# A change to a kernel

A Trainium2 kernel in raw Bass. Each change is traced through the code before it is run; then its result is given, and at the end why.

## The inputs

From the reference program:

~~~python
D_MODEL = 1024
BATCH = 1
SEQ = 256
DEPTH = 2
GRID_W = 64
CTX_LEN = 256
RET_HEADS = 4
RET_QK_HEAD = 128
RET_V_HEAD = 256
RET_QK_WIDTH = RET_HEADS * RET_QK_HEAD
RET_V_WIDTH = RET_HEADS * RET_V_HEAD
CONV_WIDTH = 1024
CONV_TAPS = 3
D_FF = 2816
CHUNK = 128
N_MOD = 9
ROPE_BASE = 10000.0
NORM_EPS = 1e-6
IN_SECTIONS = (RET_QK_WIDTH, RET_V_WIDTH, RET_QK_WIDTH, RET_V_WIDTH, CONV_WIDTH, CONV_WIDTH, CONV_WIDTH, D_MODEL, D_MODEL)
IN_WIDTH = 2 * RET_QK_WIDTH + 2 * RET_V_WIDTH + 3 * CONV_WIDTH + 2 * D_MODEL
KV_WIDTH = RET_QK_WIDTH + RET_V_WIDTH
kernel_name = "hybrid_retention_shortconv_macaron_dit"
_drawn_inputs = setup_inputs
def setup_inputs(seed: int = 0) -> dict:
    key = jax.random.key(seed)
    ks = jax.random.split(key, 20)
    def nrm(k, shape, scale=1.0):
        return jax.random.normal(k, shape, jnp.float32) * scale
    base_decay = jnp.log1p(-jnp.power(2.0, -5.0 - jnp.arange(RET_HEADS, dtype=jnp.float32)))
    return {
        "x": nrm(ks[0], (BATCH, SEQ, D_MODEL)),
        "c": nrm(ks[1], (BATCH, D_MODEL)),
        "ctx": nrm(ks[2], (BATCH, CTX_LEN, D_MODEL)),
        "c_ctx": nrm(ks[3], (D_MODEL,)),
        "norm_w": 1.0 + nrm(ks[4], (DEPTH, 3, D_MODEL), 0.05),
        "w_mod": nrm(ks[5], (DEPTH, D_MODEL, N_MOD * D_MODEL), 0.3 * D_MODEL ** -0.5),
        "b_mod": nrm(ks[6], (DEPTH, N_MOD * D_MODEL), 0.02),
        "ffn1_w_up": nrm(ks[7], (DEPTH, D_MODEL, 2 * D_FF), D_MODEL ** -0.5),
        "ffn1_w_down": nrm(ks[8], (DEPTH, D_FF, D_MODEL), D_FF ** -0.5),
        "w_in": nrm(ks[9], (DEPTH, D_MODEL, IN_WIDTH), D_MODEL ** -0.5),
        "ret_log_decay": base_decay[None, None, :] * (1.0 + nrm(ks[10], (DEPTH, 2, RET_HEADS), 0.05)),
        "conv_w": nrm(ks[11], (DEPTH, CONV_TAPS, CONV_WIDTH), CONV_TAPS ** -0.5),
        "w_ret_out": nrm(ks[12], (DEPTH, RET_V_WIDTH, D_MODEL), RET_V_WIDTH ** -0.5),
        "w_conv_out": nrm(ks[13], (DEPTH, CONV_WIDTH, D_MODEL), CONV_WIDTH ** -0.5),
        "w_out": nrm(ks[14], (DEPTH, D_MODEL, D_MODEL), D_MODEL ** -0.5),
        "ffn2_w_up": nrm(ks[15], (DEPTH, D_MODEL, 2 * D_FF), D_MODEL ** -0.5),
        "ffn2_w_down": nrm(ks[16], (DEPTH, D_FF, D_MODEL), D_FF ** -0.5),
        "final_norm_w": 1.0 + nrm(ks[17], (D_MODEL,), 0.05),
    }
def setup_inputs(seed=0):
    import zlib
    import numpy as np
    out = dict(_drawn_inputs(seed))
    spreads = {}
    factors = {'c_ctx': 3.007, 'norm_w': 2.982}
    for name, (base, spread) in spreads.items():
        noise = np.random.default_rng([zlib.crc32(name.encode()), seed]).standard_normal(out[name].shape)
        drawn = base * np.exp(spread * noise) if base else spread * noise
        out[name] = __import__('jax').numpy.asarray(drawn.astype(out[name].dtype))
    for name, factor in factors.items():
        out[name] = (out[name] * factor).astype(out[name].dtype)
    return out
~~~

## The kernel

This version passes the check below. Parts that the changes do not touch are left out, as marked.

~~~python
import math
from contextlib import ExitStack
import numpy as np
import concourse.bass as bass
from concourse import mybir
F32 = mybir.dt.float32
F32R = mybir.dt.float32r
ACT = mybir.ActivationFunctionType
ALU = mybir.AluOpType
AXX = mybir.AxisListType.X
P = 128
D = 1024
KT = D // P
NX = 256
NC = 256
DEPTH = 2
# ... lines 17 to 59 left out
HALF = 256
# ... lines 61 to 64 left out
        self.bank, self.use = bank, use
class Stage:
    def __init__(self, kind, layer, T, which=0):
        self.kind, self.layer, self.T, self.which = kind, layer, T, which
        self.segs = T // NX
        self.cols = slice(0, T)
        self.split = 0
# ... lines 72 to 81 left out
    def acc(self, bank):
        self.uses[bank] += 1
        return Acc(bank, self.uses[bank])
# ... lines 85 to 100 left out
def plan():
    p = Plan()
    def stage(kind, layer, T, units, operands=0, which=0):
# ... lines 104 to 108 left out
        if s.wide and kind in ("up", "q", "g", "conv", "gates"):
# ... lines 110 to 121 left out
    for layer in range(DEPTH):
        last = layer == DEPTH - 1
# ... lines 124 to 163 left out
    for at, s in enumerate(p.stages):
        after = p.stages[at + 1] if at + 1 < len(p.stages) else None
# ... lines 166 to 172 left out
        elif s.kind in ("up", "k"):
# ... lines 174 to 207 left out
        elif s.kind == "g":
            for c in range(s.early, s.n):
                s.acc.append(p.acc(c if s.wide else c % 4))
        elif s.kind in ("conv", "gates"):
            s.acc = []
            for c in range(s.n):
                totals(s.u + c, 1)
                s.acc.append(p.acc(c % (8 if s.wide and s.kind == "conv" else 4)))
        elif s.rows:
# ... lines 217 to 219 left out
            if s.kind == "down":
                s.rest_acc = p.acc(0)
            if s.kind == "out":
                after.halves = [p.hn, p.hn + 1]
                p.hn += 2
        elif s.kind in ("down", "out"):
# ... lines 226 to 232 stand in the diff
                    if c == 0:
                        s.acc.append(p.acc(n % 4))
            totals(s.u + (KT - s.split) * pt, s.split * pt)
            order = [(n, None) for n in range(KT - s.split)]
            for h in range(2):
                order += [(n, h) for n in range(KT - s.split, KT)]
# ... lines 239 to 249 stand in the diff
            after.ss_acc = [p.acc(4) for _ in after.halves]
    user, uses = {}, {}
    for s in p.stages:
        rows = s.layer == DEPTH - 1 and s.T == NX
        for c in range(s.n):
            u = s.u + c
            slot = (u + (rows and s.kind in ("up", "down"))) % SLOTS
# ... lines 257 to 262 left out
            elif rows and s.kind == "down" and JF - 8 <= c < JF - 4:
# ... lines 264 to 268 left out
def build(nc, x, c, ctx_in, c_ctx, norm_w, w_mod, b_mod, up1, down1, w_in, log_decay, conv_w,
# ... lines 270 to 282 left out
    Y = place("Y", [P, KT, 2, 512], F32R)
    zone = cursor[0]
    cursor[0] += 98304
    Z = place("Z", [P, JF, 2, 512], F32R, zone)
# ... lines 287 to 302 left out
    M = place("M", [P, KT, 2, 512], F32R, zone + 65536)
    PARTS = place("PARTS", [P, 2, 2, 512], F32, zone + 90112)
# ... lines 305 to 313 left out
    S = place("S", [P, JF, 2, 512], F32, zone)
# ... lines 315 to 320 left out
    SQACC = place("SQACC", [P, 512])
    RB = place("RB", [P, 512])
    CV = place("CV", [P, 512])
# ... lines 324 to 328 left out
    ONES = place("ONES", [P, P])
# ... lines 330 to 341 left out
    with es:
        B = [es.enter_context(nc.psum_tensor(f"bank{i}", [P, 512], F32)) for i in range(8)]
        def sem(name):
            return es.enter_context(nc.semaphore(name))
        raw_landed = [sem(f"raw_landed{s}") for s in range(SLOTS + 5)]
        mod_landed = [sem(f"mod_landed{s}") for s in range(2)]
        drained = [sem(f"drained{b}") for b in range(8)]
        wm_landed = [sem(f"wm_landed{b}") for b in range(16)]
        c_landed, vec_landed, keep_landed, lg_landed, mixc_landed = (
            sem("c_landed"), sem("vec_landed"), sem("keep_landed"), sem("lg_landed"), sem("mixc_landed"))
        x_landed = [sem("x_landed"), sem("ctx_landed")]
        gate_done, half_copied, taken = sem("gate_done"), sem("half_copied"), sem("taken")
        gates_set, gate_rows, final_landed = sem("gates_set"), sem("gate_rows"), sem("final_landed")
        ht_turned, row_done, xrow_done, xsq_done, ssb_done = (
            sem("ht_turned"), sem("row_done"), sem("xrow_done"), sem("xsq_done"), sem("ssb_done"))
# ... lines 357 to 364 stand in the diff
            sem("sq_done"), sem("sqsum_done"), sem("ss_done"), sem("rb_done"))
        y_done, yhi_done, ylo_done, amul_done, gate_set = (
            sem("y_done"), sem("yhi_done"), sem("ylo_done"), sem("amul_done"), sem("gate_set"))
        rot_landed = [sem("k_swapped"), sem("q_swapped")]
        rope_part, rope_done = sem("rope_part"), sem("rope_done")
        kq_hi, kq_lo = sem("kq_hi"), sem("kq_lo")
        v_hi, v_lo, p_hi, p_lo = sem("v_hi"), sem("v_lo"), sem("p_hi"), sem("p_lo")
        exp_done, dec_part, dec_done = sem("exp_done"), sem("dec_part"), sem("dec_done")
        score_done, ov_done, osq_done, osum_done, on_done = (
            sem("score_done"), sem("ov_done"), sem("osq_done"), sem("osum_done"), sem("on_done"))
        hss_done, hrb_done = sem("hss_done"), sem("hrb_done")
        half_row_done, half_scaled, half_base_done = (
            sem("half_row_done"), sem("half_scaled"), sem("half_base_done"))
        mod_step, mod_fin, mod_sum, mods_ready = (
            sem("mod_step"), sem("mod_fin"), sem("mod_sum"), sem("mods_ready"))
        small_set, vec_turned, x_turned = (
            sem("small_set"), sem("vec_turned"), sem("x_turned"))
        c_turned, sc_wide, wm_used, cols_done, mods0_done = (
            sem("c_turned"), sem("sc_wide"), sem("wm_used"), sem("cols_done"), sem("mods0_done"))
        x_summed, ctx_summed, x_rooted, x_inverse, diag_done, rb0_done = (
            sem("x_summed"), sem("ctx_summed"), sem("x_rooted"), sem("x_inverse"), sem("diag_done"), sem("rb0_done"))
        xn_done, full_done, y0_hi, y0_lo = (
            sem("xn_done"), sem("full_done"), sem("y0_hi"), sem("y0_lo"))
        left_done, right_done, out_stored = sem("left_done"), sem("right_done"), sem("out_stored")
# ... lines 389 to 423 left out
        HCOLS = (slice(0, HALF), slice(HALF, 2 * HALF))
        def drain_wait(eng, acc):
            eng.wait_ge(drained[acc.bank], acc.use)
        def bank_wait(eng, acc):
            if acc.use > 1:
                eng.wait_ge(drained[acc.bank], acc.use - 1)
        def prob(part, h, t):
            x, c = ((PXR, PCR), (PXH, PCH), (PXL, PCL))[part]
# ... lines 432 to 434 left out
        def unit_words(u):
            for s in stages:
                if s.u <= u < s.u + s.n:
                    short = s.kind == "down" and not s.rows and (u - s.u) % 3 == 2
                    return (JF - 2 * KT) * P if short else UW
            return UW
        def piece_index(sec, k):
            return KT * (sec - 2) + k
# ... lines 443 to 449 stand in the diff
                slot = pl.slot[u]
                if pl.prior[u] is not None:
                    sp.wait_ge(unit_done, pl.prior[u] + 1)
                dst = raw_weights(u)
                if slot < SLOTS:
                    dst = dst.rearrange("p (k n) -> p k n", k=src.shape[1])
# ... lines 456 to 543 left out
        def _(pe):
            mm = nc.tensor.matmul
# ... lines 546 to 550 left out
            def wide_unit(u, bank, X, cols, operands):
                pe.wait_ge(hi_done, u + 1)
# ... lines 553 to 556 left out
                pe.wait_ge(lo_done, u + 1)
                for k in range(KT):
                    ins = mm(bank[:, 0:HALF], wblock(u, 1, k), X[:, k, 0, cols], start=False, stop=(k == KT - 1))
                ins.then_inc(unit_done, 1)
            def mod_total(u):
                if u in pl.totals:
                    sec = pl.totals[u]
                    bank_wait(pe, pl.total_acc[sec])
                    pe.wait_ge(mod_fin, 8 * (sec - 1))
                    mm(B[5][:, 0:64], CK[:, CK_QS:CK_QS + P], MR[:], start=True, stop=True).then_inc(mod_sum, 1)
            def unit(s, cc, acc, X, k0=0, nk=KT, first=True, end=True, operands=None):
                u = s.u + cc
                mod_total(u)
                if first:
                    bank_wait(pe, acc)
                if s.wide:
                    return wide_unit(u, B[acc.bank], X, s.cols, operands)
                pe.wait_ge(lo_done, u + 1)
                for kk in range(nk):
                    if operands is not None:
                        pe.wait_ge(oplo_done, operands + k0 + kk + 1)
                    ins = block_mm(B[acc.bank][:, 0:s.T], u, kk, X, k0 + kk, s.cols,
                                   first and kk == 0, end and kk == nk - 1)
                ins.then_inc(unit_done, 1)
            def first_products(s, h, cols, k, units):
                y = KT * s.halves[h]
                pe.wait_ge(yhi_done, y + k + 1)
                for cc in units:
                    for part in range(2):
                        mm(B[cc][:, cols], wblock(s.u + cc, part, k), Y[:, k, 0, cols],
                           start=(k == 0 and part == 0), stop=False)
                pe.wait_ge(ylo_done, y + k + 1)
                for cc in units:
                    ins = mm(B[cc][:, cols], wblock(s.u + cc, 0, k), Y[:, k, 1, cols],
                             start=False, stop=(k == KT - 1))
# ... lines 592 to 598 stand in the diff
                pe.wait_ge(lo_done, s.u + 3)
# ... lines 600 to 613 stand in the diff
                into = halves2(B[bank][:])
                mm(into, X[:, k, 0, TCOLS[t]], w[0], start=(k == 0), stop=False)
                mm(into, X[:, k, 0, TCOLS[t]], w[1], start=False, stop=False)
                return mm(into, X[:, k, 1, TCOLS[t]], w[0], start=False, stop=(k == s.n - 1))
            def row_product_half(s, k, t, c, e, X, bank):
                w = [weights(s.u + k, part) for part in range(2)]
                w = [halves2(a[:, 512 * c:512 * c + 512]) if pl.slot[s.u + k] < SLOTS else a[:, c, :, :] for a in w]
                into = halves2(B[bank][:])[:, 0, :]
                mm(into, X[:, k, 0, TCOLS[t]], w[0][:, e, :], start=(e == 1 and k == s.n - 4), stop=False)
                mm(into, X[:, k, 0, TCOLS[t]], w[1][:, e, :], start=False, stop=False)
                return mm(into, X[:, k, 1, TCOLS[t]], w[0][:, e, :], start=False, stop=(k == s.n - 1))
            def last_bank(s, X, operands):
                row_product(s, s.n - 5, 1, 1, X, s.acc[3].bank).then_inc(unit_done, 1)
                bank_wait(pe, s.rest_acc)
                for e, acc in enumerate((s.acc[3], s.rest_acc)):
                    for k in range(s.n - 4, s.n):
                        ins = row_product_half(s, k, 1, 1, e, X, acc.bank)
                        if e == 1:
                            ins.then_inc(unit_done, 1)
                    if e == 0:
                        ins.then_inc(half_row_done, 1)
            def row_stage(s, X, operands, between=None):
                last = s.n - 5
                for k in range(last):
                    pe.wait_ge(lo_done, s.u + k + 1)
                    pe.wait_ge(oplo_done, operands + k + 1)
                    for i in range(4):
                        if k == 0:
                            bank_wait(pe, s.acc[i])
                        ins = row_product(s, k, i // 2, i % 2, X, s.acc[i].bank)
                    ins.then_inc(unit_done, 1)
                for i in range(4):
# ... lines 646 to 648 left out
                    for k in range(last, s.n):
                        if i == 0:
                            pe.wait_ge(lo_done, s.u + k + 1)
                            pe.wait_ge(oplo_done, operands + k + 1)
                        ins = row_product(s, k, i // 2, i % 2, X, s.acc[i].bank)
                        if i == 3:
                            ins.then_inc(unit_done, 1)
# ... lines 656 to 667 left out
            def row_units(s, t, between=None):
                if t == 0:
                    for cc in range(4):
                        bank_wait(pe, s.acc[cc])
                        pe.wait_ge(lo_done, s.u + cc + 1)
                for k in range(KT):
# ... lines 674 to 676 left out
                    for cc in range(4):
                        hi, lo = wblock(s.u + cc, 0, k), wblock(s.u + cc, 1, k)
                        if k:
                            mm(B[cc][:, TCOLS[t]], lo, Y[:, k, 0, TCOLS[t]], start=False, stop=False)
                        ins = mm(halves2(B[cc][:])[:, :, TCOLS[t]], hi, Y[:, k, :, TCOLS[t]],
                                 start=(k == 0), stop=(k == KT - 1))
                        if k == 0:
                            mm(B[cc][:, TCOLS[t]], lo, Y[:, k, 0, TCOLS[t]], start=False, stop=False)
                        if t == 1 and k == KT - 1:
                            ins.then_inc(unit_done, 1)
            def keep_clock(n, bank=6):
                for _ in range(n):
                    mm(B[bank][:, 0:P], ONES[:], ONES[:], start=True, stop=True)
            def sumsq(s, h):
# ... lines 691 to 700 stand in the diff
            ident = CK[:, CK_ID:CK_ID + P]
            pe.wait_ge(c_landed, 32)
            nc.tensor.transpose(B[6][:, 0:2 * KT], CROWS[:], ident[0:2 * KT, 0:2 * KT]).then_inc(c_turned, 1)
            keep_clock(6, 3)
            for s in stages:
                T = s.T
                if s.kind == "ada":
                    up_s = follows(s)
                    def modulation(b):
                        g, sec = b // 4, 1 - b % 4 // 2
                        acc = s.rows[g][sec]
                        if b % 2 == 0:
                            bank_wait(pe, acc)
                        pe.wait_ge(wm_landed[b], 16)
                        for kk in range(4):
                            ins = mm(B[acc.bank][32 * kk:32 * kk + 32, 0:GROUP], SCW[:, 4 * (b % 2) + kk, :],
# ... lines 717 to 719 left out
                    def columns(g, sec):
                        acc = s.cols_acc[g][sec]
                        bank_wait(pe, acc)
# ... lines 723 to 727 left out
                    def first_units(ks, units):
                        for cc in units:
                            if 0 in ks:
                                bank_wait(pe, up_s.acc[cc])
                                pe.wait_ge(lo_done, up_s.u + cc + 1)
                        for k in ks:
# ... lines 734 to 739 left out
                            for cc in units:
                                ins = mm(B[cc][:], HI[cc][:, k * P:(k + 1) * P], Y[:, k, 1, :],
                                         start=False, stop=(k == KT - 1))
                                if k == KT - 1:
                                    ins.then_inc(unit_done, 1)
                    for half in range(2):
                        pe.wait_ge(x_landed[half], 16)
                        for k in range(KT):
                            if half == 0:
                                bank_wait(pe, s.turn[k])
# ... lines 750 to 754 left out
                    bank_wait(pe, s.vec_acc)
# ... lines 756 to 765 left out
                    bank_wait(pe, s.rb_acc)
                    pe.wait_ge(diag_done, 4)
                    mm(B[6][:], ONES[:], DIAG[:], start=True, stop=True).then_inc(rb0_done, 1)
# ... lines 769 to 804 left out
                elif s.kind in ("up", "k"):
                    before = stages[stages.index(s) - 1]
# ... lines 807 to 833 left out
                elif s.kind == "ret":
# ... lines 835 to 842 left out
                    def scores(h):
                        for half in range(2):
                            acc = s.sc[h, half]
                            bank_wait(pe, acc)
# ... lines 847 to 850 left out
                        if not small:
                            bank_wait(pe, s.sc[h, 2])
# ... lines 853 to 856 left out
                    def outputs(h):
# ... lines 858 to 861 left out
                        for e in range(s.nO):
                            pe.wait_ge(p_lo, s.score + s.nP * h + 2 + e)
                            bank_wait(pe, s.pv[h, e])
# ... lines 865 to 874 left out
                    def head_sumsq(h):
                        pe.wait_ge(osum_done, s.hh + h + 1)
                        bank_wait(pe, s.hs[h])
# ... lines 878 to 898 left out
                elif s.kind == "gates":
                    for cc in range(s.n):
                        ready = {2: s.o - 2 * KT, 3: s.o - KT}.get(cc)
                        unit(s, cc, s.acc[cc], (Y, Y, R, C)[cc % 4], operands=ready)
                        if s.wide and cc in (8, 12, 16, 20):
                            i = cc // 4 - 2
                            a = follows(s).ht[i]
                            bank_wait(pe, a)
# ... lines 907 to 915 left out
                elif s.kind in ("down", "out"):
                    X, pt = (Z, 3) if s.kind == "down" else (M, 1)
                    nx = follows(s)
                    for n in range(KT - s.split):
                        for part in range(pt):
                            nk = min(KT, JF - KT * part)
                            ready = s.o - (JF if s.kind == "down" else KT) if n == 0 else None
                            unit(s, n * pt + part, s.acc[n], X, KT * part, nk, part == 0, part == pt - 1, ready)
                    tail = range(s.u + (KT - s.split) * pt, s.u + s.n)
                    for u in tail:
                        mod_total(u)
                    for h, cols in enumerate(HCOLS):
                        bank_wait(pe, s.half_acc[h])
                        for i, u in enumerate(tail):
                            part, to = i % pt, i // pt
                            bank = B[s.half_acc[h].bank][:, to * HALF:(to + 1) * HALF]
                            nk = min(KT, JF - KT * part)
                            if h == 0:
                                pe.wait_ge(lo_done, u + 1)
                            for kk in range(nk):
                                ins = block_mm(bank, u, kk, X, KT * part + kk, cols,
# ... lines 937 to 946 stand in the diff
            split_at = [0]
            def split_upto(u):
                while split_at[0] <= min(u, last_u - 1):
                    v = split_at[0]
                    split_at[0] += 1
                    act.wait_ge(raw_landed[pl.slot[v]], pl.landed[v])
                    A(weights(v, 0), raw_weights(v), ACT.Copy).then_inc(hi_done, 1)
# ... lines 954 to 957 left out
                        act.wait_ge(mod_step, 2 * (i - 1))
                    layer, within = sec // SECTIONS, sec % SECTIONS
                    act.dma_start(MODRAW[i % 2][:], w_mod[layer][k * P:(k + 1) * P, within * UW:(within + 1) * UW]
                                  ).then_inc(mod_landed[i % 2], 16)
            def step(u):
                split_upto(u + LEAD)
# ... lines 964 to 970 stand in the diff
                    dst = SQACC[:, cols]
                elif n == KT - 1:
                    dst = CV[:, cols]
                else:
                    if n > 2:
                        act.wait_ge(sqsum_done, s.add[n - 2, None])
                    dst = TMP[:, n % 2, cols]
                A(dst, H[:, n, cols], ACT.Square).then_inc(sq_done, 1)
            def root(s, h):
                cols, acc = HCOLS[h], s.ss_acc[h]
                act.wait_ge(ss_done, s.halves[h] + 1)
                A(RB[:, cols], B[4][:, 0:HALF], ACT.Sqrt, bias=EPST[:, 0:1], scale=1.0 / D).then_inc(drained[acc.bank], 1)
            def y_hi(s, h, ks):
                cols = HCOLS[h]
                which = 2 * s.which if s.kind == "up" else 1
                shift = MODS[:, SECTIONS * s.layer + 3 * which, h, :]
                for k in ks:
                    act.wait_ge(y_done, KT * s.halves[h] + k + 1)
                    A(Y[:, k, 0, cols], TMP[:, k % 4, cols], ACT.Identity, bias=shift[:, k:k + 1]).then_inc(yhi_done, 1)
            def upper_half(s, cc, dst):
                act.wait_ge(unit_done, s.u + cc + 1)
# ... lines 992 to 998 left out
            def row_square(r, t, c):
# ... lines 1000 to 1003 left out
                A(halves2(CV[:]), xrow(t, c), ACT.Square, accum_out=SS4[:, 2 * t + c:2 * t + c + 1]).then_inc(xsq_done, 1)
# ... lines 1005 to 1017 left out
            def y_rows(s, t, ks):
                for k in ks:
                    act.wait_ge(y_done, KT * s.halves[t] + k + 1)
                    A(Y[:, k, 0, TCOLS[t]], TMP[:, k % 4, 0:P], ACT.Copy).then_inc(yhi_done, 1)
# ... lines 1022 to 1033 left out
            def mix_load(s):
                if s.kind == "k":
                    act.wait_ge(unit_done, s.u)
# ... lines 1037 to 1050 left out
            A(SC[:].rearrange("p c k -> p (c k)"), B[6][:, 0:2 * KT], ACT.Silu).then_inc(drained[6], 1)
# ... lines 1052 to 1058 left out
            for s in stages:
# ... lines 1060 to 1099 left out
                elif s.kind == "up":
                    for cc in range(s.n):
# ... lines 1102 to 1115 left out
                        elif cc % 2 == 0:
                            act.wait_ge(unit_done, s.u + cc + 1)
                            if j > 1:
                                drain_wait(act, s.acc[2 * (j - 2) + 1])
                            A(TMP[:, o % 2, cols], B[s.acc[cc].bank][:, cols], ACT.Silu
                              ).then_inc(drained[s.acc[cc].bank], 1)
# ... lines 1122 to 1127 left out
                elif s.rows and s.kind == "out":
                    nx = follows(s)
# ... lines 1130 to 1147 left out
                elif s.rows:
# ... lines 1149 to 1151 left out
                    for t in range(2):
# ... lines 1153 to 1157 left out
                        else:
                            for e in range(2):
                                act.wait_ge(xrow_done, 8 + e)
                                act.wait_ge(xsq_done, 7 + e)
                                A(CV[:, 0:HALF], xrow(1, 1)[:, e, :], ACT.Square, accum_out=SSQ[:, e:e + 1]).then_inc(xsq_done, 1)
# ... lines 1163 to 1171 left out
                elif s.kind in ("down", "out"):
                    pt = 3 if s.kind == "down" else 1
                    nx = follows(s)
                    for n in range(KT - s.split):
                        for part in range(pt):
                            step(s.u + n * pt + part)
                        square(s, n, None, s.acc[n])
                    tail = KT - s.split
                    for u in range(s.u + tail * pt, s.u + s.n):
                        mod_loads(u)
                    split_upto(nx.u + 2)
# ... lines 1183 to 1195 stand in the diff
                    dst = KTT if s.kind == "k" else QTT
                    for cc in range(4):
                        step(s.u + cc)
                        if s.kind == "q" and cc == 1:
                            swapped(s.layer, 0, KTT, stages[stages.index(s) - 1].acc)
                        if s.wide:
                            upper_half(s, cc, TMP[:, cc, HALF:2 * HALF])
                            continue
                        act.wait_ge(unit_done, s.u + cc + 1)
                        A(dst[:, cc, cols], B[s.acc[cc].bank][:, cols], ACT.Copy, scale=scale
                          ).then_inc(drained[s.acc[cc].bank], 1)
                elif s.kind == "v":
# ... lines 1208 to 1210 left out
                    for cc in range(8):
# ... lines 1212 to 1226 left out
                        if cc % 4 == 3:
                            act.wait_ge(unit_done, s.u + cc + 1)
                            for tt in range(4):
                                b = s.acc[4 * (cc // 4) + tt].bank
                                A(VR[s.layer][cc // 4][:, :, tt, :], B[b][:].rearrange("p (a n) -> p a n", a=2), ACT.Copy
                                  ).then_inc(drained[b], 1)
                        if cc == 4:
                            value_hi(s, 0)
                elif s.kind == "ret":
                    def head_out(h):
                        for e in range(s.nO):
                            act.wait_ge(ov_done, s.ov + s.nO * h + e + 1)
                            A(O[:, 2 * h:2 * h + 2, e * NX:(e + 1) * NX],
                              B[s.pv[h, e].bank][:].rearrange("p (a b) -> p a b", a=2), ACT.Copy
                              ).then_inc(drained[s.pv[h, e].bank], 1)
# ... lines 1242 to 1247 left out
                    def head_root(h):
# ... lines 1249 to 1252 left out
                        A(RB[:, cols], B[b][:, cols], ACT.Sqrt, bias=EPST[:, 0:1], scale=1.0 / DV
                          ).then_inc(drained[b], 1)
# ... lines 1255 to 1325 left out
                elif s.kind == "gates":
                    for cc in range(s.n):
# ... lines 1328 to 1360 left out
                        elif role == 1:
# ... lines 1362 to 1364 left out
                            A(CV[:, cols], B[s.acc[cc].bank][:, cols], ACT.Sigmoid
                              ).then_inc(drained[s.acc[cc].bank], 1)
# ... lines 1367 to 1372 left out
        def _(dve):
# ... lines 1374 to 1376 left out
            def split_upto(u):
                while split_at[0] <= min(u, last_u - 1):
                    v = split_at[0]
                    split_at[0] += 1
                    dve.wait_ge(hi_done, v + 1)
                    V_.tensor_tensor(weights(v, 1), raw_weights(v), weights(v, 0).bitcast(F32), ALU.subtract).then_inc(lo_done, 1)
# ... lines 1383 to 1393 left out
            def mod_reduce(sec):
                dve.wait_ge(mod_step, 2 * KT * (sec - 1))
                for r in range(4):
# ... lines 1397 to 1401 left out
                    V_.tensor_reduce(MR[:, 16 * r:16 * r + 16], MT[:].rearrange("p (b k) -> p b k", k=32),
                                     AXX, ALU.add).then_inc(mod_fin, 1)
            def mod_store(sec):
# ... lines 1405 to 1414 left out
                ins.then_inc(drained[5], 1)
# ... lines 1416 to 1432 left out
            def add_square(s, n, h=None):
                cols = s.cols if h is None else HCOLS[h]
                dve.wait_ge(sq_done, s.sq[n, h])
                if s.add[n, h] > 1:
                    dve.wait_ge(sqsum_done, s.add[n, h] - 1)
                square = CV[:, cols] if n == KT - 1 else TMP[:, n % 2, cols]
                V_.tensor_tensor(SQACC[:, cols], SQACC[:, cols], square, ALU.add).then_inc(sqsum_done, 1)
            norm_count, gate_count = [0], [0]
            def norm_scale(s):
# ... lines 1442 to 1445 left out
                for cond in range(2):
                    V_.scalar_tensor_tensor(AMUL[:, cond, :], section(s.layer, 3 * which + 1)[:, cond, :], 1.0, w,
                                            ALU.add, ALU.mult).then_inc(amul_done, 1)
            def reciprocal(s, h):
                n = s.halves[h]
                drain_wait(dve, s.ss_acc[h])
# ... lines 1452 to 1458 stand in the diff
                def y_lo(k):
                    dve.wait_ge(yhi_done, y + k + 1)
                    V_.scalar_tensor_tensor(Y[:, k, 1, cols], TMP[:, k % 4, cols], shift[:, h, k:k + 1],
                                            Y[:, k, 0, cols].bitcast(F32), ALU.add, ALU.subtract).then_inc(ylo_done, 1)
                for k in range(KT):
                    if k >= 4:
                        dve.wait_ge(ylo_done, y + k - 3)
                    V_.scalar_tensor_tensor(TMP[:, k % 4, cols], H[:, k, cols], AMUL[:, h, k:k + 1], RB[:, cols],
# ... lines 1467 to 1472 stand in the diff
                mods_wait(SECTIONS * s.layer + sec)
                gate_count[0] += 1
                V_.tensor_scalar(GATE[:], section(s.layer, sec), factor, None, ALU.mult).then_inc(gate_set, 1)
                dve.wait_ge(gate_set, gate_count[0])
            def residual(s, n, acc, h=None, to=0):
                for cond in range(s.segs) if h is None else (h,):
                    cols = HCOLS[cond]
                    src = cols if h is None else HCOLS[to]
# ... lines 1481 to 1486 stand in the diff
                V_.tensor_copy(gate_row(r, c).rearrange("p a (b q) -> p a b q", b=2), rows[:, c, :, :, :]).then_inc(dense, 1)
            def row_residual(s, r, t, c):
                i = 2 * t + c
                acc, part = s.acc[i], PARTS[:, c, :, HALF:2 * HALF]
                if i < 3:
                    dve.wait_ge(row_done, 3 * r + i + 1)
                else:
                    dve.wait_ge(unit_done, s.u + s.n)
                V_.tensor_tensor(part, halves2(B[acc.bank][:]), gate_row(r, c), ALU.mult).then_inc(drained[acc.bank], 1)
                drain_wait(dve, acc)
                V_.tensor_tensor(xrow(t, c), part, xrow(t, c), ALU.add).then_inc(xrow_done, 1)
            def last_residual(s, e):
                part, x = PARTS[:, 1, :, HALF:2 * HALF], xrow(1, 1)
                if e == 0:
                    dve.wait_ge(half_row_done, 1)
                    V_.tensor_tensor(part, halves2(B[s.acc[3].bank][:]), gate_row(1, 1), ALU.mult).then_inc(half_scaled, 1)
                    dve.wait_ge(half_scaled, 1)
                    V_.tensor_tensor(x, part, x, ALU.add).then_inc(xrow_done, 1)
                else:
                    dve.wait_ge(xrow_done, 8)
                    dve.wait_ge(unit_done, s.u + s.n)
# ... lines 1508 to 1510 left out
                    V_.tensor_tensor(x[:, 1, :], part[:, 1, :], x[:, 1, :], ALU.add).then_inc(xrow_done, 1)
            def row_inverse(r, t):
                dve.wait_ge(xroot_done, 2 * r + t + 1)
                V_.reciprocal(RT4[:, t:t + 1], RT4[:, t:t + 1]).then_inc(xinv_done, 1)
            def xn_rows(t):
# ... lines 1516 to 1518 left out
                V_.tensor_scalar(halves2(SQACC[:]), xrow(t, 0), RT4[:, t:t + 1], None, ALU.mult).then_inc(xn_left, 1)
# ... lines 1520 to 1539 left out
            def merge(s, cc, src, dst=None):
                dve.wait_ge(half_copied, s.hc + cc + 1)
                acc = s.acc[cc]
                V_.tensor_tensor(src if dst is None else dst, B[acc.bank][:, 0:HALF], src, ALU.add
                                 ).then_inc(drained[acc.bank], 1)
# ... lines 1545 to 1553 left out
            V_.memset(ONES[:], 1.0).then_inc(small_set, 1)
# ... lines 1555 to 1560 left out
            for s in stages:
                T, cols = s.T, s.cols
                if s.kind == "ada":
                    def mods0(g, sec):
# ... lines 1565 to 1569 left out
                        V_.tensor_tensor(MODS[:, sec, :, 2 * g:2 * g + 2],
                                         B[acc.bank][:, 0:4].rearrange("p (m c) -> p c m", c=2),
                                         both(VT[:, at:at + 2]), ALU.add).then_inc(drained[acc.bank], 1)
# ... lines 1573 to 1645 left out
                elif s.kind == "up":
                    for cc in range(s.n):
# ... lines 1648 to 1659 left out
                        elif cc % 2 == 1:
                            if cc > 1:
                                operand_lo(s, o - 1, Z)
                            dve.wait_ge(unit_done, u + 1)
                            drain_wait(dve, s.acc[cc - 1])
                            V_.tensor_tensor(TMP[:, 2 + o % 2, cols], B[s.acc[cc].bank][:, cols], TMP[:, o % 2, cols],
                                             ALU.mult).then_inc(drained[s.acc[cc].bank], 1)
                        mod_work(u)
                    operand_lo(s, s.o + JF - 1, Z)
                elif s.rows and s.kind == "out":
                    nx = follows(s)
# ... lines 1671 to 1709 left out
                elif s.kind in ("down", "out"):
                    pt = 3 if s.kind == "down" else 1
                    nx = follows(s)
                    set_gate(s)
                    for n in range(KT - s.split):
                        for part in range(pt):
                            step(s.u + n * pt + part)
                            if part < pt - 1:
                                mod_work(s.u + n * pt + part)
                        dve.wait_ge(unit_done, s.u + (n + 1) * pt)
                        residual(s, n, s.acc[n]).then_inc(drained[s.acc[n].bank], 1)
                        if 0 < n < KT - 1:
                            add_square(s, n)
                        mod_work(s.u + n * pt + pt - 1)
                    tail = KT - s.split
                    for u in range(s.u + tail * pt, s.u + s.n):
# ... lines 1726 to 1744 stand in the diff
                        if s.wide:
                            merge(s, cc, TMP[:, cc, HALF:2 * HALF], QTT[:, cc, cols])
                        mod_work(s.u + cc)
                elif s.kind == "v":
                    def heads2(ap):
                        return ap.rearrange("p (a n) -> p a n", a=1).broadcast_to([P, 2, NX])
                    cos, sin = heads2(CM[:, CM_COS:CM_COS + NX]), heads2(CM[:, CM_SIN:CM_SIN + NX])
                    at = stages.index(s)
                    dve.wait_ge(mixc_landed, 16 * (s.layer + 1))
                    for cc in range(8):
                        step(s.u + cc)
                        if cc < 4:
# ... lines 1757 to 1773 left out
                            V_.tensor_tensor(src, a, b, ALU.add).then_inc(rope_done, 1)
# ... lines 1775 to 1780 left out
                        if 2 <= cc < 6:
# ... lines 1782 to 1788 left out
                            V_.tensor_tensor(DEC[:, h, 0:2, :].rearrange("p a n -> p (a n)"), G4[:, 0, :], G4[:, 1, :],
                                             ALU.add).then_inc(dec_done, 1)
                            dve.wait_ge(exp_done, e + 4)
                            V_.tensor_tensor(DEC[:, h, 2:4, :].rearrange("p a n -> p (a n)"), G4[:, 2, :], G4[:, 3, :],
                                             ALU.add).then_inc(dec_done, 1)
                        if cc == 6:
                            value_lo(s, 0)
                elif s.kind == "ret":
                    nP, nO = s.nP, s.nO
                    dve.wait_ge(dec_done, 2 * HEADS * (s.layer + 1))
                    def probs(h):
                        if h >= 2:
                            dve.wait_ge(ov_done, s.ov + nO * (h - 1))
                        for t in range(nP):
# ... lines 1803 to 1806 left out
                            V_.tensor_tensor(dst, B[bank][:].rearrange("p (a n) -> p a n", a=2), d, ALU.mult
                                             ).then_inc(drained[bank], 1)
# ... lines 1809 to 1813 left out
                    def head_norm(h):
                        drain_wait(dve, s.hs[h])
                        V_.reciprocal(RB[:, cols], RB[:, cols]).then_inc(hrb_done, 1)
# ... lines 1817 to 1820 left out
                    def head_sum(h):
                        dve.wait_ge(osq_done, s.hh + h + 1)
                        t = TMP[:, 2 * (h % 2), cols]
                        V_.tensor_tensor(t, t, TMP[:, 2 * (h % 2) + 1, cols], ALU.add).then_inc(osum_done, 1)
# ... lines 1825 to 1976 left out
def kernel(**inputs):
# ... lines 1978 to 1982 left out
    for name in _INS + ["keep", "mix"]:
        a = np.ascontiguousarray(inputs[name] if name in inputs else tables[name])
        arrays[f"in_{name}_dram"] = a
        args.append(nc.dram_tensor(f"in_{name}_dram", a.shape, mybir.dt.from_np(a.dtype), kind="ExternalInput").ap())
    args.append(nc.dram_tensor("out_0_dram", (1, NX, D), F32, kind="ExternalOutput").ap())
# ... lines 1988 to 1990 left out
~~~

## The check

Each version is built for the chip and then run in the instruction-level simulator with its race detector on. The run must end, and the outputs must be finite and agree with the reference within bounds. A version can fail by a data race, a semaphore race, a deadlock, NaN or inf, wrong values, a read of memory that it has not written, or a refusal by the build. The simulator fills memory that was never written with NaN and refuses most reads of bytes that still belong to an earlier tile.

## Change 1, to the kernel above

~~~diff
--- before.py
+++ after.py
@@ -226,7 +226,6 @@
             pt = 3 if s.kind == "down" else 1
             s.split = 1 if s.kind == "down" else 2
             s.acc, s.sq, s.add = [], {}, {}
-            last = KT if s.split == 1 else KT - 1
             for n in range(KT - s.split):
                 for c in range(pt):
                     totals(s.u + n * pt + c, 1)
@@ -239,11 +238,11 @@
             for n, h in order:
                 p.sq += 1
                 s.sq[n, h] = p.sq
-                if 0 < n < last:
+                if n:
                     p.add += 1
                     s.add[n, h] = p.add
-            p.splits += 1
             s.splits = p.splits
+            p.splits += s.split
             s.half_acc = [p.acc(7), p.acc(6)]
             after.halves = [p.hn, p.hn + 1]
             p.hn += 2
@@ -357,8 +356,8 @@
         xroot_done, xinv_done, xn_left, xn_right, xn_turned, scaled, dense = (
             sem("xroot_done"), sem("xinv_done"), sem("xn_left"), sem("xn_right"), sem("xn_turned"), sem("scaled"),
             sem("dense"))
-        hi_done, lo_done, unit_done, half_done = (
-            sem("hi_done"), sem("lo_done"), sem("unit_done"), sem("half_done"))
+        hi_done, lo_done, unit_done, half_done, tail_added = (
+            sem("hi_done"), sem("lo_done"), sem("unit_done"), sem("half_done"), sem("tail_added"))
         prod_done, ophi_done, oplo_done, mix_done = (
             sem("prod_done"), sem("ophi_done"), sem("oplo_done"), sem("mix_done"))
         sq_done, sqsum_done, ss_done, rb_done = (
@@ -443,7 +442,7 @@
         def follows(s):
             return stages[stages.index(s) + 1]
         def last_add(s, h):
-            return s.add[KT - s.split, h]
+            return s.add[KT - 1, h]
         @block.sync
         def _(sp):
             def load(u, src):
@@ -592,7 +591,7 @@
                     if h == 1 and k == KT - 1:
                         ins.then_inc(unit_done, 1)
             def first_four(s, after_out, between):
-                for cc in range(4):
+                for cc in range(4 if after_out else 3):
                     mod_total(s.u + cc)
                 for cc in range(3):
                     bank_wait(pe, s.acc[cc])
@@ -600,14 +599,19 @@
                 for h, cols in enumerate(HCOLS):
                     for k in range(KT):
                         first_products(s, h, cols, k, range(3))
-                        if h == 0 and k == (KT - 1 if after_out else 5):
+                        if h == 0 and k == (5 if after_out else 2):
                             between()
+                    if not after_out:
+                        continue
                     if h == 0:
                         bank_wait(pe, s.acc[3])
                         pe.wait_ge(lo_done, s.u + 4)
                     for k in range(KT):
                         ins = block_mm(B[3][:, cols], s.u + 3, k, Y, k, cols, k == 0, k == KT - 1)
-                ins.then_inc(unit_done, 1)
+                if after_out:
+                    ins.then_inc(unit_done, 1)
+                else:
+                    unit(s, 3, s.acc[3], Y)
             def row_product(s, k, t, c, X, bank):
                 w = [weights(s.u + k, part) for part in range(2)]
                 w = [halves2(a[:, 512 * c:512 * c + 512]) if pl.slot[s.u + k] < SLOTS else a[:, c, :, :] for a in w]
@@ -691,10 +695,7 @@
                 bank_wait(pe, follows(s).ss_acc[h])
                 pe.wait_ge(sqsum_done, last_add(s, h))
                 cols = HCOLS[h]
-                if s.split == 2:
-                    pe.wait_ge(sq_done, s.sq[KT - 1, h])
-                    mm(B[4][:, 0:HALF], ONES[:], CV[:, cols], start=True, stop=False)
-                mm(B[4][:, 0:HALF], ONES[:], SQACC[:, cols], start=(s.split == 1), stop=True).then_inc(ss_done, 1)
+                mm(B[4][:, 0:HALF], ONES[:], SQACC[:, cols], start=True, stop=True).then_inc(ss_done, 1)
             pe.wait_ge(small_set, 1)
             keep_clock(16, 3)
             pe.wait_ge(keep_landed, 16)
@@ -937,10 +938,10 @@
                                                part == 0 and kk == 0, part == pt - 1 and kk == nk - 1)
                                 if h == 1 and kk == nk - 1:
                                     ins.then_inc(unit_done, 1)
-                                if h == 1 and i == 0 and kk == (6 if s.kind == "down" else 5):
+                                if h == 1 and i == 0 and kk == 4:
                                     sumsq(s, 0)
-                        if h == 0:
-                            ins.then_inc(half_done, 1)
+                            if h == 0 and part == pt - 1:
+                                ins.then_inc(half_done, 1)
         @block.scalar
         def _(act):
             A = nc.scalar.activation
@@ -964,7 +965,10 @@
                 mod_loads(u)
             def square(s, n, h, acc):
                 cols = s.cols if h is None else HCOLS[h]
-                drain_wait(act, acc)
+                if h is not None and n < KT - 1:
+                    act.wait_ge(tail_added, h + 1)
+                else:
+                    drain_wait(act, acc)
                 if n == 0:
                     if follows(s).halves[0]:
                         act.wait_ge(ss_done, follows(s).halves[0])
@@ -1183,13 +1187,16 @@
                     A(RT4[:, 3:4], EPST[:, 0:1], ACT.Sqrt)
                     for n in range(tail, KT):
                         square(s, n, 0, s.half_acc[0])
+                    if s.kind == "out":
+                        split_upto(nx.u + 3)
                     root(nx, 0)
-                    y_hi(nx, 0, range(KT))
+                    y_hi(nx, 0, range(6))
                     for n in range(tail, KT):
                         square(s, n, 1, s.half_acc[1])
-                    split_upto(nx.u + 3)
+                    y_hi(nx, 0, range(6, KT))
                     mix_load(nx)
                     root(nx, 1)
+                    split_upto(nx.u + 3)
                     y_hi(nx, 1, range(KT))
                 elif s.kind == "k" or s.kind == "q":
                     scale = DK ** -0.5 if s.kind == "k" else 1.0
@@ -1452,7 +1459,7 @@
                 V_.reciprocal(RB[:, HCOLS[h]], RB[:, HCOLS[h]]).then_inc(rb_done, 1)
                 dve.wait_ge(rb_done, n + 1)
                 dve.wait_ge(amul_done, 2 * norm_count[0])
-            def norm(s, h):
+            def norm(s, h, before=None):
                 which = 2 * s.which if s.kind == "up" else 1
                 shift = section(s.layer, 3 * which)
                 cols, y = HCOLS[h], KT * s.halves[h]
@@ -1467,6 +1474,13 @@
                                             ALU.mult, ALU.mult).then_inc(y_done, 1)
                     if k:
                         y_lo(k - 1)
+                    if before is not None and k == 5:
+                        for n in range(KT - before.split, KT):
+                            tail_residual(before, n, 1)
+                    elif before is not None and k > 5:
+                        n = k if before.split == 2 else KT - 1
+                        if k == 6 or before.split == 2:
+                            add_square(before, n, 1)
                 y_lo(KT - 1)
             def set_gate(s):
                 sec, factor = (5, 1.0) if s.kind == "out" else (6 * s.which + 2, 0.5)
@@ -1481,6 +1495,17 @@
                     ins = V_.scalar_tensor_tensor(H[:, n, cols], B[acc.bank][:, src], GATE[:, cond, n:n + 1],
                                                   H[:, n, cols], ALU.mult, ALU.add)
                 return ins
+            def tail_residual(s, n, h):
+                to, pt = n - (KT - s.split), s.n // KT
+                if h == 0:
+                    dve.wait_ge(half_done, s.splits + to + 1)
+                else:
+                    dve.wait_ge(unit_done, s.u + (n + 1) * pt)
+                ins = residual(s, n, s.half_acc[h], h, to)
+                if n == KT - 1:
+                    ins.then_inc(drained[s.half_acc[h].bank], 1)
+                else:
+                    ins.then_inc(tail_added, 1)
             def gate_row_dense(r, c):
                 dve.wait_ge(gate_rows, 32 + 16 * 7)
                 rows = MODACC[:, r, :].rearrange("p (q c a b) -> p c a b q", c=2, a=2, b=2)
@@ -1726,19 +1751,15 @@
                         mod_work(u)
                     split_upto(nx.u + 2)
                     norm_scale(nx)
-                    for h in range(2):
-                        if h == 0:
-                            dve.wait_ge(half_done, s.splits)
-                        else:
-                            dve.wait_ge(unit_done, s.u + s.n)
-                        for to in range(s.split):
-                            ins = residual(s, tail + to, s.half_acc[h], h, to)
-                        ins.then_inc(drained[s.half_acc[h].bank], 1)
-                        add_square(s, tail, h)
-                        if h == 1:
-                            split_upto(nx.u + 3)
-                        reciprocal(nx, h)
-                        norm(nx, h)
+                    for n in range(tail, KT):
+                        tail_residual(s, n, 0)
+                        add_square(s, n, 0)
+                    if s.kind == "out":
+                        split_upto(nx.u + 3)
+                    reciprocal(nx, 0)
+                    norm(nx, 0, s)
+                    reciprocal(nx, 1)
+                    norm(nx, 1)
                 elif s.kind == "k" or s.kind == "q":
                     for cc in range(4):
                         step(s.u + cc)
~~~

### Trace

1. The hunks in order.
- Plan, 226: `last` is removed.
- Plan, 239: `s.add` now covers every n > 0; `s.splits` is taken before `p.splits += s.split`.
- 357: new semaphore `tail_added`.
- 443: `last_add` returns `s.add[KT - 1, h]`.
- PE `first_four`: fewer `mod_total` calls up front after "down", `between()` moves earlier, and unit 3 runs through `unit` after "down" (bank 3).
- PE `sumsq`: the CV matmul goes; one matmul of SQACC into bank 4.
- PE tail: `sumsq(s, 0)` at kk == 4; `half_done` once per tail output.
- ACT `square`: waits on `tail_added` for n < 7 with h given.
- ACT tail: `y_hi`, `square` and `split_upto` are reordered.
- DVE `norm`: takes `before`, and runs the h = 1 residuals and adds inside its loop.
- DVE `tail_residual`: new; banks 7 and 6, H, `half_done`, `unit_done`, `tail_added`, `drained`.
- DVE tail: rewritten per n; the `split_upto(nx.u + 3)` after "down" goes.

2. Counts. For "down", split = 1, pt = 3, tail n = 7. PE increments `half_done` at i = 2 only, and DVE waits for `s.splits + 1`. For "out", split = 2, pt = 1, tail n = 6, 7. PE increments at i = 0 and i = 1, and DVE waits for `s.splits + 1` and `s.splits + 2`. The plan adds `s.split` per stage, which agrees. The `s.add` order for "out" is 1..5, (6,0), (7,0), (6,1), (7,1), and DVE issues the adds in that order (k = 6 gives n = 6, k = 7 gives n = 7). For "down", (7,1) is added at k = 6 only. `drained` still rises once per half, at n = 7.

3. How often is `tail_added` waited on? Only "out" stages without `rows` increment it, twice each. The wait `act.wait_ge(tail_added, h + 1)` uses absolute values 1 and 2. A second such stage would find both already met. The plan line `if s.kind == "out": after.halves = ...` under `elif s.rows:` shows that an "out" stage of the row kind exists. With DEPTH = 2 that leaves layer 0 as the split one, provided there is one "out" per layer; the lines that create the stages are left out. On that reading the values 1 and 2 are each met by one increment.

4. The "out" stage, h = 0, on PE. `h` is the outer loop and `i` the inner. With `s.half_acc = [p.acc(7), p.acc(6)]`, `bank = B[7][:, to * HALF:(to + 1) * HALF]`:
- i = 0, to = 0: eight `block_mm` into B[7][:, 0:256], then `half_done` = splits + 1.
- i = 1, to = 1: `pe.wait_ge(lo_done, u + 1)`, then eight `block_mm` into B[7][:, 256:512], then `half_done` = splits + 2.

Between the two groups PE waits only on `lo_done`. Before the tail, DVE and ACT have both run `split_upto(nx.u + 2)`, which covers that unit.

5. The same half on DVE. `tail_residual(s, 6, 0)` has to = 0 and waits `half_done >= splits + 1`. It then runs `scalar_tensor_tensor(H[:, n, cols], B[acc.bank][:, src], ...)` with `src = HCOLS[0]`, a read of B[7][:, 0:256] on all 128 partitions. Is that read ordered against the i = 1 writes into B[7][:, 256:512]? It comes after group 0. It is not after group 1, which would need splits + 2. Group 1 is not after it either: the read increments `tail_added`, on which only ACT waits. The removed code waited `dve.wait_ge(half_done, s.splits)` for an increment placed on the last matmul of the whole half, and that wait closed this place. The Trainium skill, page "PSUM — Partial Sum Buffer", states that a TensorE write and a VectorE read in one bank and quadrant collide even at disjoint columns. It says the guard has to go by bank and not by address. So bank 7 is read and written with no order between the two. DVE has finished its splits by then and stands at the wait, so the overlap is also the likely timing.

6. The "out" stage, h = 1. `tail_residual(before, 6, 1)` waits `unit_done >= s.u + 7`, the end of group i = 0 in B[6][:, 0:256]. The old wait was `s.u + s.n` = s.u + 8. Group i = 1 writes B[6][:, 256:512]. This read sits at k = 5 of `norm(nx, 0)`, after `reciprocal`, which follows `root` and `ss_done`. `sumsq(s, 0)` is issued at kk = 4 of i = 0, before group 1. The chain therefore passes only through a matmul earlier than group 1, and bank 6 has the same unordered pair, met later.

7. The "down" stage. There is one tail output. For h = 0 the wait follows part 2; for h = 1 it is `s.u + 24`, the end of the stage. No matmul writes the bank during the read.

8. TMP in "out": `square(s, 6, 1)` writes TMP[:, 0, 256:512], while `norm(nx, 0)` uses columns 0:256. Its wait `s.add[4, None]` covers the earlier full-width reader. `add_square(6, 1)` reads it at k = 6 of `norm(nx, 0)`. `norm(nx, 1)` overwrites it after `reciprocal(nx, 1)`, which comes through `ss_done` from `last_add` = (7,1), so the bytes are free. CV for n = 7 is now read by DVE after `sq_done`, and its next writer lies behind the same chain.

9. Is there a cycle between ACT and DVE? DVE at k = 5 issues `y_lo(4)`, which needs `y_hi` 4. ACT runs `y_hi(nx, 0, range(6))`, needing `y_done` up to k = 5, which is given. The residuals for h = 1 need only PE's tail, which is past `sumsq(s, 0)`. At k = 6, `y_lo(5)` is free and `add_square` needs a square that ACT issues next. At k = 7, `y_lo(6)` needs `y_hi` 6, which ACT issues after the squares; square (7,1) needs `drained[6]` from k = 5. `y_hi` 7 needs `y_done` of k = 7, issued before that. No cycle forms.

10. Unit 3 of the next stage. After "out", ACT splits it before `root(nx, 0)` and DVE before `reciprocal(nx, 0)`. Its load needs only earlier units, as far as the slot plan is printed. After "down", PE needs `lo_done >= s.u + 4` only at the end of `first_four`. DVE supplies it in a `step` of the next stage; where that is an "up", the line is left out. `between()` at k = 2 waits for add (7,1) at DVE's k = 6, which needs nothing from later PE work.

11. Weighing. Counts agree and no cycle shows. The read of bank 7 in step 5 is unordered against PE's writes to the other half of that bank on every schedule, in the "out" stage of layer 0, and step 6 repeats it on bank 6. The `tail_added` constant would matter only in a second split "out" stage. The forecast is a PSUM bank conflict; a pass is possible only if the detector goes by bytes and not by bank.

Verdict before the run: it fails with a data race (chance of passing: 22 in 100).

### Result

The version failed with a data race.

~~~text
PsumBankConflict: PSUM bank conflict (core 0): DVE READ(bank7) and the earlier PE WRITE(bank7) both use PSUM bank 7, partitions 0-31, and nothing orders them: the earlier instruction is PE instruction #4221 and engine DVE is only synchronized with PE instructions through #4197.
Prior Instruction I-5836 :  PE Matmult out=[dt.float32@bank7_set+256:[[512, 128], [1, 256]]] in=[dt.float32r@M_72_set+7168:[[8192, 128], [1, 256]], dt.float32r@LO5_120_set+896:[[1024, 128], [1, 128]]] start_tensor_calc=False stop_tensor_calc=True tile_size=(128, 128) tile_position=(0, 0)  update:S[half_done]++1
Current Instruction I-17654 : DVE TensorScalarPtr wait:S[half_done]>=2 out=[dt.float32@H_49_set+3072:[[4096, 128], [1, 256]]] in=[dt.float32@bank7_set:[[512, 128], [1, 256]], dt.float32@GATE_140_set+6:[[16, 128], [1, 1]], dt.float32@H_49_set+3072:[[4096, 128], [1, 256]]] op0=AluOpType.mult reverse0=False op1=AluOpType.add reverse1=False apply_transpose=False is_tensor_scalar_addr=False is_scalar_tensor_tensor=True is_tensor_tensor_scan=False negate_second_output=False  update:S[tail_added]++1
~~~

## Trying a fix

Steps 5 and 6 found it: the DVE read of `bank7` waits `half_done` >= 2, synchronizing through PE #4197, while PE #4221 writes `bank7_set+256`. The first tail read must wait for the whole half's increments; bank 6 needs `s.u + s.n` likewise.

~~~diff
--- before.py
+++ after.py
@@ -1497,9 +1497,9 @@
                 return ins
             def tail_residual(s, n, h):
-                to, pt = n - (KT - s.split), s.n // KT
+                to = n - (KT - s.split)
                 if h == 0:
-                    dve.wait_ge(half_done, s.splits + to + 1)
+                    dve.wait_ge(half_done, s.splits + s.split)
                 else:
-                    dve.wait_ge(unit_done, s.u + (n + 1) * pt)
+                    dve.wait_ge(unit_done, s.u + s.n)
                 ins = residual(s, n, s.half_acc[h], h, to)
                 if n == KT - 1:
~~~

Both residuals of a half now start after PE's last write to its bank, so neither bank 7 nor bank 6 is read beside a write. For "down" both counts stay the same. The later waits need only PE's tail, whose `sumsq(s, 0)` depends on finished h = 0 adds, so no cycle appears. The risk left is a second fault in the reordered `split_upto`, `between()` or `TMP` uses, partly in unprinted lines; a pass is likelier. Chance of passing: 77 in 100.

The patched version passed the check.

The pass confirms that the patched waits close the bank 7 pair and bring no deadlock here; the patched version was not run on a chip. It cures the fault: both reads of a half follow the last write to their bank. The bank 6 wait was not tested alone. What goes is the overlap of the n = 6 residual with the second group's matmuls; a separate bank for that output in `s.half_acc`, with its own `bank_wait` and drain, would be another place to mend.

## Why change 1 failed

Rule, from the Trainium skill, page "PSUM — Partial Sum Buffer": two engines in one bank and quadrant must be ordered, even at disjoint columns. The original kernel shared the bank too, but incremented `half_done` only after the whole half. A chip would be harmed where the accesses overlap: by that page `PSUM_COLLISION`, status 1004, and mostly wrong read data (not run).

The trace in hindsight. Step 5 decided it, with the counts of step 4. The result settles the doubt of step 11: the detector goes by bank, not by bytes. The remark on likely timing in step 5 was a guess that the message does not test. Steps 3 and 10 rested on left-out lines, as did "waits only on `lo_done`" in step 4, since `block_mm` is not printed. The bank 6 fault of step 6 was not reached, and the patched version mends it before any run shows it. That version's pass agrees with steps 2 and 9: the counts fit and no cycle forms.

To carry over. When a change makes the wait before a PSUM read finer, from a whole half to one output, list every matmul that still writes the same bank and quadrant after the new increment. Each must be ordered before or after the read; disjoint columns do not make the read safe.
